# A change to a kernel

A Trainium2 kernel in raw Bass. Each change is traced through the code before it is run; then its result is given, and at the end why.

## The inputs

From the reference program:

~~~python
D_MODEL = 1024
BATCH = 1
SEQ = 1024
DEPTH = 2
N_MIXERS = 4
BLOCK = 128
CONV_K = 4
ROPE_THETA = 10000.0
EPS = 1e-6
LN_EPS = 1e-5
DEEPNORM_ALPHA = (2 * DEPTH) ** 0.25
DEEPNORM_BETA = (8 * DEPTH) ** -0.25
GDN_HEADS = 8
GDN_DK = 128
GDN_DV = 128
GDN_CHUNK = 64
GDN_QK = GDN_HEADS * GDN_DK
GDN_V = GDN_HEADS * GDN_DV
GDN_CONV = 2 * GDN_QK + GDN_V
GDN_IN = GDN_CONV + GDN_V + 2 * GDN_HEADS
SWA_HEADS = 16
SWA_KV_HEADS = 2
SWA_HD = 64
SWA_WINDOW = 128
SWA_Q = SWA_HEADS * SWA_HD
SWA_KV = SWA_KV_HEADS * SWA_HD
SWA_IN = SWA_Q + 2 * SWA_KV + SWA_Q
FOX_HEADS = 16
FOX_HD = 64
FOX_W = FOX_HEADS * FOX_HD
FOX_IN = 4 * FOX_W + FOX_HEADS
MLSTM_HEADS = 8
MLSTM_DQK = 64
MLSTM_DV = 128
MLSTM_CHUNK = 64
MLSTM_QKW = MLSTM_HEADS * MLSTM_DQK
MLSTM_V = MLSTM_HEADS * MLSTM_DV
MLSTM_IN = 2 * MLSTM_QKW + 3 * MLSTM_V + 2 * MLSTM_HEADS
kernel_name = "hybrid_interleaved_gdn_swa_fox_mlstm"
~~~

The reference program's inputs, by name, type and shape:

~~~text
x: float32 [1, 1024, 1024]
a_w_in: float32 [1, 1024, 4112]
a_conv: float32 [1, 4, 3072]
a_a_log: float32 [1, 8]
a_dt_bias: float32 [1, 8]
a_norm_g: float32 [1, 128]
a_w_out: float32 [1, 1024, 1024]
b_w_in: float32 [1, 1024, 2304]
b_sinks: float32 [1, 16]
b_w_out: float32 [1, 1024, 1024]
c_w_in: float32 [0, 1024, 4112]
c_f_bias: float32 [0, 16]
c_q_norm: float32 [0, 64]
c_k_norm: float32 [0, 64]
c_w_out: float32 [0, 1024, 1024]
d_w_in: float32 [0, 1024, 4112]
d_conv: float32 [0, 4, 1024]
d_gate_bias: float32 [0, 16]
d_norm_g: float32 [0, 128]
d_w_out: float32 [0, 1024, 1024]
ln_g: float32 [2, 1024]
ln_b: float32 [2, 1024]
~~~

## The kernel

This version passes the check below. Parts that the changes do not touch are left out, as marked.

~~~python
from contextlib import ExitStack
import numpy as np
import concourse.bass as bass
from concourse import mybir
F32 = mybir.dt.float32
F32R = mybir.dt.float32r
ALU = mybir.AluOpType
ACT = mybir.ActivationFunctionType
P = 128
SEQ = 1024
DM = 1024
NT = SEQ // P
NK = DM // P
HALF = 512
ALPHA = float(4 ** 0.25)
EPS = 1e-6
LN_EPS = 1e-5
NEG = -1e30
GH = 8
CONV_K = 4
QKV_TILES = 3 * GH
TILES = QKV_TILES + GH
GDN_IN = 4112
GATE_COL = 128 * TILES
QKV_GROUPS = 2 * QKV_TILES
SH = 16
HD = 64
KVH = 2
SWA_Z0 = 1280
SCALE = HD ** -0.5
UNITS = SH // 4 * NT
WR = 10
SLICES = 3 * NK
PASSES = 3
GROUP = NK * PASSES
STEP = 6
def plan(p):
    if p < GH:
        groups = list(range(6 * p, 6 * p + 6))
    elif p < GH + 2:
        groups = list(range(QKV_GROUPS + GH * (p - GH), QKV_GROUPS + GH * (p - GH + 1)))
    else:
        groups = []
    last = 2 * TILES - 2
    events = []
    for i, g in enumerate(groups):
        t0 = GROUP * i
        for q in range(0, GROUP, STEP):
            events.append((t0 + q, 0, ("mm", g, q)))
        end = t0 + GROUP - 0.5
        events.append((end, 1, ("end", g, 0)))
        if g % 2 == 0 and g // 2 + 1 < TILES:
            events.append((t0 + 4, 1, ("weights", g // 2 + 1, 0)))
            if g // 2 + 2 < TILES:
                events.append((t0 + 16, 1, ("fetch", g // 2 + 2, 0)))
        if g % 2 == 0 and g // 2 + 1 < TILES:
            events.append((t0 + 9, 1, ("low", g // 2 + 1, 0)))
        for k in range(5 if g < QKV_GROUPS else 2):
            if g < last:
                events.append((end + 0.2 + k * 4.2, 2, ("piece", g, k)))
            elif k == 0:
                events.append((end + 0.2, 2, ("piece", g, k)))
    slots = []
    if 0 <= p - 3 < GH:
        slots += [("OF", 0)]
    if 0 <= p - 1 < GH:
        slots += [("T", 0)]
    if 0 <= p - 3 < GH:
        slots += [("OS", 0)]
    if 0 <= p - 1 < GH:
        slots += [("T", 1)]
    if 0 <= p - 3 < GH:
        slots += [("OT", 0)]
    if 0 <= p - 1 < GH:
        slots += [("M", c) for c in range(NT + 1)]
    if 0 <= p - 2 < GH:
        slots += [("X", 0)] + [("L", i) for i in range(4)] + [(n, c) for c in range(NT) for n in "ABC"]
    span = GROUP * max(len(groups), 1)
    for i, (n, c) in enumerate(slots):
        events.append(((i + 0.5) * span / len(slots), 3, (n, c, 0)))
    events.sort(key=lambda e: (e[0], e[1]))
    out = [e[2] for e in events]
    if p == GH + 2:
        out += [("piece", last, 1), ("piece", last + 1, 1)]
    return [e for e in out]
PLANS = [plan(p) for p in range(GH + 3)]
class Link:
    def __init__(self, eng, sem):
        self.eng, self.sem, self.n = eng, sem, 0
    def next(self, ins):
        ins.then_inc(self.sem, 1)
        self.n += 1
    def wait(self):
        self.eng.wait_ge(self.sem, self.n)
def hybrid_trunk(nc, x, a_w_in, a_conv, a_a_log, a_dt_bias, a_norm_g, a_w_out, b_w_in, b_sinks, b_w_out,
                 ln_g, ln_b, rope_cos, rope_sin, out, stop=None):
    wa = a_w_in[0]
    wb = b_w_in[0]
    w_out = [a_w_out[0], b_w_out[0]]
    blocks_in = nc.dram_tensor("blocks_in", [2, NT * 4, 32, 32], F32).ap()
    blocks_out = nc.dram_tensor("blocks_out", [2, NT * 4, 32, 32], F32).ap()
    ctx = ExitStack()
    with ctx:
        def sem(name):
            return ctx.enter_context(nc.semaphore(name))
        def sbuf(stack, name, shape, dt=F32):
            return stack.enter_context(nc.sbuf_tensor(name, shape, dt))
        ps = ctx.enter_context(nc.psum_tensor("ps", [P, 8, HALF], F32))
# ... lines 109 to 112 left out
        st = ExitStack()
        qT = [sbuf(st, f"qT{i}", [P, SEQ]) for i in range(3)]
        kT = [sbuf(st, f"kT{i}", [P, SEQ]) for i in range(3)]
        vT = sbuf(st, "vT", [P, SEQ])
        k_dec = [sbuf(st, f"k_dec{i}", [P, NT, P]) for i in range(2)]
        v_tok = [sbuf(st, f"v_tok{i}", [P, NT, P]) for i in range(2)]
        aT = [sbuf(st, f"aT{i}", [P, NT, P]) for i in range(2)]
        nT = [sbuf(st, f"nT{i}", [P, NT, P]) for i in range(2)]
        xT = sbuf(st, "xT", [P, NT, P])
        o_tok = sbuf(st, "o_tok", [P, NT, P])
        o_flat = o_tok[:, :, :].rearrange("p a b -> p (a b)")
# ... lines 124 to 134 left out
        v_new = sbuf(st, "v_new", [P, P])
        decay = [sbuf(st, f"decay{i}", [P, P]) for i in range(2)]
        blocks = sbuf(st, "blocks", [32, 32, 32])
        rank1 = sbuf(st, "rank1", [32, 256])
        tri = sbuf(st, "tri", [P, P])
        causal = sbuf(st, "causal", [P, P])
        sc = {n: sbuf(st, "sc_" + n, [P, GH, NT]) for n in
              ("beta", "g", "gc", "exp", "nexp", "kdec", "elast", "ssk", "ssq", "cj", "ncj", "rk", "aq", "sso")}
# ... lines 143 to 145 left out
        sq_junk = sbuf(st, "sq_junk", [P, 2, P])
# ... lines 147 to 218 left out
        s_tr = sem("s_tr")
        s_sq = sem("s_sq")
        s_tev = sem("s_tev")
# ... lines 222 to 224 left out
        s_gcr = sem("s_gcr")
        s_dp = sem("s_dp")
        s_dt = sem("s_dt")
        s_kk = sem("s_kk")
        s_m = sem("s_m")
# ... lines 230 to 238 left out
        s_xl = sem("s_xl")
# ... lines 240 to 242 left out
        s_oq = sem("s_oq")
        s_y = sem("s_y")
        s_vnew = sem("s_vnew")
        s_su = sem("s_su")
        s_av = sem("s_av")
        s_state = sem("s_state")
        s_o = sem("s_o")
# ... lines 250 to 254 left out
        s_otev = sem("s_otev")
        s_out = sem("s_out")
        L = []
# ... lines 258 to 294 left out
        def bank_free(eng, g):
            if g < 0:
                eng.wait_ge(s_gev, g + 3)
            elif g < QKV_GROUPS:
                eng.wait_ge(s_evac, g + 1)
            else:
                eng.wait_ge(s_zt, g - QKV_GROUPS + 1)
        def channel_tile(w):
            return (w % 3) * GH + w // 3 if w < QKV_TILES else w
        @block.sync
        def _(sp):
# ... lines 306 to 312 left out
            for h in range(GH):
                sp.wait_ge(s_m, NT * (h + 1))
                for b in range(4):
                    sp.dma_start(blocks_in[h % 2].rearrange("(c b) j i -> b j c i", b=4)[b],
                                 nT[h % 2][32 * b:32 * b + 32, :, 32 * b:32 * b + 32]).then_inc(s_pin, 16)
                sp.wait_ge(s_pin, 64 * (h + 1))
                sp.dma_start(blocks[:, :, :], blocks_in[h % 2]).then_inc(s_pb, 16)
# ... lines 320 to 322 left out
                if h:
                    sp.wait_ge(s_y, NT * h)
                else:
                    sp.wait_ge(s_const, 12)
# ... lines 327 to 420 left out
        def _(pe):
# ... lines 422 to 433 left out
            for w in range(QKV_TILES):
                buf = (qT[0], kT[0], qT[1])[w // 8]
                mm = pe.transpose(ps[:, 2, CONV_K * w:CONV_K * (w + 1)], buf[0:CONV_K, (w % 8) * P:(w % 8 + 1) * P],
                                  ident[0:CONV_K, 0:CONV_K])
            mm.then_inc(s_ctr, 1)
            pe.wait_ge(s_xlo, 2 * NT)
            def project(g, q):
# ... lines 441 to 446 left out
                for i in range(q, q + STEP):
# ... lines 448 to 450 left out
                    mm = pe.matmul(ps[:, g % 2, :], lhs[:, k, :], rhs[:, k, HALF * b:HALF * (b + 1)],
                                   start=(i == 0), stop=(i == GROUP - 1))
                if q + STEP == GROUP:
                    mm.then_inc(s_group, 1)
            for g in (-2, -1):
                for q in range(0, GROUP, STEP):
                    project(g, q)
            pe.wait_ge(s_gev, 2)
            for c in range(NT):
                mm = pe.transpose(ps[:, 3, 16 * c:16 * (c + 1)], gates[:, c * P:(c + 1) * P], ident[0:16, 0:16])
            mm.then_inc(s_gtr, 1)
            pe.wait_ge(s_gd, 3)
            g_all = sc["g"][:, :, :].rearrange("p h c -> p (h c)")
            pe.matmul(ps[:, 3, 128:192], tri[:, :], g_all, start=True, stop=True)
            pe.matmul(ps[:, 3, 192:256], tri[:, P - 1:P].broadcast_to([P, P]), g_all,
                      start=True, stop=True).then_inc(s_gc, 1)
            def token_major(h, i):
                if i == 0:
                    pe.wait_ge(s_silu, 6 * (h + 1))
                    if h >= 2:
                        pe.wait_ge(s_vnew, NT * (h - 1))
                        pe.wait_ge(s_xl, 2 * (h - 1))
                    if h >= 3:
                        pe.wait_ge(s_otev, 2 * (h - 2))
                if 2 * h + i > 0:
                    pe.wait_ge(s_tev, 2 * h + i)
                for bank, src in ((6, qT[h % 3]), (7, kT[h % 3]), (5, vT)):
                    for c in range(4):
                        mm = pe.transpose(ps[:, bank, c * P:(c + 1) * P],
                                          src[:, (4 * i + c) * P:(4 * i + c + 1) * P], ident[:, :])
                mm.then_inc(s_tr, 1)
            def scores(h, c):
                if c == 0:
                    pe.wait_ge(s_tev, 2 * h + 2)
                else:
                    pe.wait_ge(s_dp, NT * h + c)
                pe.matmul(ps[:, 7, 0:P], sc["g"][:, h, c:c + 1].broadcast_to([P, P]), tri[:, :],
                          start=True, stop=True).then_inc(s_gcr, 1)
                if c >= 2:
                    pe.wait_ge(s_m, NT * h + c - 1)
                elif h >= 2:
                    if c == 0:
                        pe.wait_ge(s_state, 7 * (h - 1))
                    else:
                        pe.wait_ge(s_o, NT * (h - 1))
                elif h == 1:
                    pe.wait_ge(s_m, NT * h + c - 1)
                bank = (4, 2)[c % 2]
                cut = slice(c * P, (c + 1) * P)
                pe.matmul(ps[:, bank, 0:P], kT[h % 3][:, cut], kT[h % 3][:, cut], start=True, stop=True)
                pe.matmul(ps[:, bank, P:2 * P], kT[h % 3][:, cut], qT[h % 3][:, cut],
                          start=True, stop=True).then_inc(s_kk, 1)
            def level(h, i):
                n = nT[h % 2]
                if i == 0:
                    pe.wait_ge(s_xr, h + 1)
                    if h >= 1:
                        pe.wait_ge(s_otev, 2 * h)
                elif i == 1:
                    pe.wait_ge(s_ut, 2 * h + 1)
                    pe.wait_ge(s_dp, NT * min(h + 2, GH))
                elif i == 2:
                    pe.wait_ge(s_xl, 2 * h + 1)
                else:
                    pe.wait_ge(s_ut, 2 * h + 2)
                for c in range(NT):
                    if i == 0:
                        for a in (0, 64):
                            b = a + 32
                            mm = pe.matmul(ps[b:b + 32, 6, 32 * c:32 * c + 32], n[a:a + 32, c, b:b + 32],
                                           xr[a:a + 32, c, 0:32], start=True, stop=True)
                    elif i == 1:
                        for a in (0, 64):
                            b = a + 32
                            mm = pe.matmul(ps[a:a + 32, 7, 32 * c:32 * c + 32], uT[b:b + 32, c, 0:32],
                                           xT[b:b + 32, c, b:b + 32], start=True, stop=True)
                        mm = pe.matmul(ps[32:64, 7, 32 * c:32 * c + 32], xT[32:64, c, 32:64], uT[32:64, c, 0:32],
                                       start=True, stop=True)
                    elif i == 2:
                        mm = pe.matmul(ps[64:128, 6, 64 * c:64 * c + 64], n[0:64, c, 64:128], xr[0:64, c, 0:64],
                                       start=True, stop=True)
                    else:
                        mm = pe.matmul(ps[0:64, 7, 64 * c:64 * c + 64], uT[64:128, c, 0:64], xT[64:128, c, 64:128],
                                       start=True, stop=True)
                mm.then_inc(s_lv, 1)
            def with_state(h, c):
                if c == 0:
                    return
                cut = slice(c * P, (c + 1) * P)
                pe.wait_ge(s_state, 7 * h + c)
                pe.wait_ge(s_o, NT * h + c)
                pe.matmul(ps[:, 2, 0:P], kT[h % 3][:, cut], state[:, :], start=True, stop=True).then_inc(s_ks, 1)
                if 7 * h + c - 1 > 0:
                    pe.wait_ge(s_oq, 7 * h + c - 1)
                pe.matmul(ps[:, 3, 0:P], qT[h % 3][:, cut], state[:, :], start=True, stop=True).then_inc(s_qs, 1)
            def solve(h, c):
                if c == 0:
                    pe.wait_ge(s_xl, 2 * h + 2)
                    pe.wait_ge(s_vs, h + 1)
                    rhs = v_tok[h % 2][:, 0, :]
                else:
                    pe.wait_ge(s_resid, 7 * h + c)
                    rhs = resid[:, :]
                pe.matmul(ps[:, 5, 0:P], xT[:, c, :], rhs, start=True, stop=True).then_inc(s_y, 1)
            def update(h, c):
                pe.wait_ge(s_vnew, NT * h + c + 1)
                if c == 0:
                    pe.wait_ge(s_m, NT * min(h + 2, GH))
                if c < NT - 1:
                    pe.matmul(ps[:, 4, 0:P], k_dec[h % 2][:, c, :], v_new[:, :], start=True, stop=True)\
                      .then_inc(s_su, 1)
                pe.matmul(ps[:, 2, P:2 * P], aT[h % 2][:, c, :], v_new[:, :], start=True, stop=True)\
                  .then_inc(s_av, 1)
            def transpose_out(h):
                pe.wait_ge(s_oscaled, h + 1)
                pe.wait_ge(s_tev, 2 * min(h + 3, GH))
                for b in range(2):
                    for c in range(4):
                        mm = pe.transpose(ps[:, 5 + b, c * P:(c + 1) * P], o_tok[:, 4 * b + c, :], ident[:, :])
                    mm.then_inc(s_ot, 1)
            for p, events in enumerate(PLANS):
                for kind, a, b in events:
                    if kind == "mm":
                        project(a, b)
                    elif kind == "T":
                        token_major(p - 1, a)
                    elif kind == "OT":
                        transpose_out(p - 3)
                    elif kind == "M" and a < NT:
                        scores(p - 1, a)
                    elif kind == "L":
# ... lines 582 to 590 left out
                def turn(t):
                    pe.wait_ge(s["ln"], t + 1)
                    for b in range(2):
                        n = 2 * t + b
                        if n >= 4:
                            pe.wait_ge(s["xlo"], n - 3)
                        for k in range(4):
                            mm = pe.transpose(ps[:, 4 + n % 4, k * P:(k + 1) * P],
                                              tok[:, t, (4 * b + k) * P:(4 * b + k + 1) * P], ident[:, :])
                        mm.then_inc(s["xtr"], 1)
# ... lines 601 to 639 left out
            def turn_tokens(n):
                pe.wait_ge(q_rope, n + 1)
                if n >= 2:
                    pe.wait_ge(q_tev, n - 1)
                for c in range(2 if n < NT else 4):
                    mm = pe.transpose(ps[:, 2 + n % 2, c * P:(c + 1) * P], qr[:, n % 2, c * P:(c + 1) * P], ident[:, :])
                mm.then_inc(q_tr, 1)
# ... lines 647 to 653 left out
            def logits(u):
                jj, n = u // NT, u % NT
                if u >= 1:
                    pe.wait_ge(s_logit, u)
                for i in range(4):
                    r = 64 * (i % 2)
                    mm = pe.matmul(ps[:, 2 + i % 2, 256 * (i // 2):256 * (i // 2 + 1)],
                                   bT[r:r + 64, 2 * jj + i // 2, n * P:(n + 1) * P],
                                   kd[r:r + 64, jj // 2, n * P:(n + 2) * P], start=True, stop=True)
                mm.then_inc(s_s, 1)
# ... lines 664 to 678 left out
            def turn_probs(u):
                pe.wait_ge(s_norm, u + 1)
                for w, done in ((0, s_pe0), (1, s_pe1)):
                    if u >= 1:
                        pe.wait_ge(done, u)
                    for i in range(4):
                        mm = pe.transpose(ps[:, 4 + w, i * P:(i + 1) * P], logit[:, u % 2, i, w * P:(w + 1) * P],
                                          ident[:, :])
                    mm.then_inc(s_pt, 1)
# ... lines 688 to 710 left out
        def _(act):
            own = Link(act, s_act)
            def fetch(w):
                if w >= 0:
                    act.wait_ge(s_wlo, w + 1)
                if w < 0:
                    act.dma_start(w_raw[:, :, 0:16], wa_tiles[:, :, GATE_COL:GDN_IN]).then_inc(s_wraw, 16)
                else:
                    c0 = P * channel_tile(w)
                    act.dma_start(w_raw[:, :, :], wa_tiles[:, :, c0:c0 + P]).then_inc(s_wraw, 16)
            def high(w):
                act.wait_ge(s_wraw, 16 * (w + 2))
                if w >= 1:
                    act.wait_ge(s_group, 2 * w)
                act.activation(w_hi[w % 2][:, :, :], w_raw[:, :, :], ACT.Copy).then_inc(s_whi, 1)
            fetch(-1)
            act.wait_ge(s_const, 5)
            high(-1)
            for n in range(2 * NT):
                act.wait_ge(s_xtr, n + 1)
                t, b = n // 2, n % 2
                act.activation(act_hi[:, 4 * b:4 * b + 4, t * P:(t + 1) * P],
                               ps[:, 4 + n % 4, :].rearrange("p (k q) -> p k q", k=4), ACT.Copy).then_inc(s_xhi, 1)
                if n == 1:
                    fetch(0)
            high(0)
            fetch(1)
            for b in range(2):
                act.wait_ge(s_group, b + 1)
                act.activation(gates[:, HALF * b:HALF * (b + 1)], ps[0:16, b, :], ACT.Copy).then_inc(s_gev, 1)
            act.wait_ge(s_gd, 1)
            act.activation(gt[:, 4], gt[:, 0], ACT.Exp).then_inc(s_ga, 1)
# ... lines 743 to 747 left out
            act.wait_ge(s_gd, 6)
            act.activation(sc["exp"][:, :, :], sc["gc"][:, :, :], ACT.Exp).then_inc(s_ga, 1)
            act.activation(sc["kdec"][:, :, :], gt[:, 1], ACT.Exp).then_inc(s_ga, 1)
            act.activation(sc["elast"][:, :, :], gt[:, 0], ACT.Exp).then_inc(s_ga, 1)
            def evacuate(g):
                b = g % 2
                act.wait_ge(s_group, g + 3)
                if g >= QKV_GROUPS:
                    if g == QKV_GROUPS:
                        act.wait_ge(s_silu, QKV_GROUPS)
                    else:
                        act.wait_ge(s_zt, g - QKV_GROUPS)
                    act.activation(th[:, :], ps[:, b, :], ACT.Tanh, scale=0.5).then_inc(s_zth, 1)
                    return
                if g >= 2:
                    act.wait_ge(s_tap, g - 1)
                    act.wait_ge(s_halo, g // 2)
                if b:
                    act.wait_ge(s_evac, g)
                    act.activation(xs[:, 1, 0:CONV_K - 1], xs[:, 0, HALF:HALF + CONV_K - 1], ACT.Copy)\
                       .then_inc(s_halo, 1)
                act.activation(xs[:, b, CONV_K - 1:], ps[:, b, :], ACT.Copy).then_inc(s_evac, 1)
            def gate_tanh(g):
                act.wait_ge(s_tap, g + 1)
                if g:
                    act.wait_ge(s_silu, g)
                act.activation(th[:, :], conv[:, :], ACT.Tanh).then_inc(s_th, 1)
            def token_major(h, i):
                act.wait_ge(s_tr, 2 * h + i + 1)
                if h >= 2:
                    act.wait_ge(s_av, NT * (h - 1))
                for q in range(4):
                    c = 4 * i + q
                    kc = ps[:, 7, q * P:(q + 1) * P]
                    n = 2 * (NT * h + c)
                    if n >= 2:
                        act.wait_ge(s_sq, n - 1)
                    act.activation(sq_junk[:, 0, :], ps[:, 6, q * P:(q + 1) * P], ACT.Square,
                                   accum_out=sc["ssq"][:, h, c:c + 1]).then_inc(s_sq, 1)
                    if n >= 2:
                        act.wait_ge(s_sq, n)
                    act.activation(sq_junk[:, 1, :], kc, ACT.Square, accum_out=sc["ssk"][:, h, c:c + 1])\
                       .then_inc(s_sq, 1)
                    act.activation(k_dec[h % 2][:, c, :], kc, ACT.Copy, scale=sc["kdec"][:, h, c:c + 1])
                act.activation(v_tok[h % 2][:, 4 * i:4 * i + 4, :],
                               ps[:, 5, :].rearrange("p (c q) -> p c q", c=4), ACT.Copy).then_inc(s_tev, 1)
            def squares(h, c):
                act.wait_ge(s_o, NT * h + c + 1)
                if NT * h + c >= 2:
                    act.wait_ge(s_sso, NT * h + c - 1)
                act.activation(sso_junk[:, c % 2, :], o_tok[:, c, :], ACT.Square, accum_out=sc["sso"][:, h, c:c + 1])\
                   .then_inc(s_sso, 1)
            for p, events in enumerate(PLANS):
                h, r, o = p - 1, p - 2, p - 3
                for kind, a, b in events:
                    if kind == "end":
                        evacuate(a)
                    elif kind == "piece" and a < QKV_GROUPS and b == 3:
                        gate_tanh(a)
                    elif kind == "weights":
                        high(a)
                    elif kind == "fetch":
                        fetch(a)
                    elif kind == "T":
                        token_major(h, a)
                    elif kind == "OF":
                        act.wait_ge(s_of, o + 1)
                        act.activation(sc["sso"][:, o, :], sc["sso"][:, o, :], ACT.Sqrt).then_inc(s_fs, 1)
                    elif kind == "OT":
                        for q in range(2):
                            act.wait_ge(s_ot, 2 * o + q + 1)
                            act.activation(tok[:, o, HALF * q:HALF * (q + 1)], ps[:, 5 + q, :], ACT.Copy)\
                               .then_inc(s_otev, 1)
                    elif kind == "M":
                        if a == 1:
                            act.wait_ge(s_ak, h + 1)
                            act.activation(sc["rk"][:, h, :], sc["rk"][:, h, :], ACT.Sqrt).then_inc(s_rk, 1)
                        if a < NT:
                            act.wait_ge(s_dp, NT * h + a + 1)
                            act.activation(decay[a % 2][:, :], decay[a % 2][:, :], ACT.Exp).then_inc(s_dt, 1)
                    elif kind == "L" and a == 0:
                        act.wait_ge(s_lv, 4 * r + 1)
                        src = ps[:, 6, 0:256].rearrange("p (c j) -> p c j", c=NT)
                        act.activation(uT[32:64, :, 0:32], src[32:64], ACT.Copy)
                        act.activation(uT[96:128, :, 0:32], src[96:128], ACT.Copy).then_inc(s_ut, 1)
                    elif kind == "L" and a == 2:
                        act.wait_ge(s_lv, 4 * r + 3)
                        act.activation(uT[64:128, :, :], ps[64:128, 6, :].rearrange("p (c j) -> p c j", c=NT),
                                       ACT.Copy).then_inc(s_ut, 1)
                    elif kind == "A" and a >= 1:
                        act.wait_ge(s_qs, 7 * r + a)
                        act.activation(q_state[:, :], ps[:, 3, 0:P], ACT.Copy, scale=sc["exp"][:, r, a:a + 1])\
                           .then_inc(s_oq, 1)
                        squares(r, a - 1)
                    elif kind == "B":
                        act.wait_ge(s_y, NT * r + a + 1)
                        act.activation(v_new[:, :], ps[:, 5, 0:P], ACT.Copy, scale=sc["cj"][:, r, a:a + 1])\
                           .then_inc(s_vnew, 1)
                    elif kind == "C" and a == NT - 1:
                        squares(r, a)
            def out_stage(i):
                s = L[i]
                src = (tok, bT)[i]
                if i == 0:
                    act.wait_ge(s_group, 2 * TILES + 2)
                else:
                    act.wait_ge(z_group, 2 * NK)
                for k in range(NK):
                    if i == 0:
                        act.wait_ge(s_gated, 2 * (k + 1))
                    else:
                        act.wait_ge(s_bg, k + 1)
                    act.activation(act_hi[:, k, :], src[:, k, :], ACT.Copy).then_inc(s["ohi"], 1)
                    if k == 0:
                        act.wait_ge((s_gated, s_bg)[i], (2 * GH, NK)[i])
                    act.wait_ge(s["wr"][k % 2], 16 * (k // 2 + 1))
                    act.activation(wo_hi[:, k, :], wo_raw[:, k % 2, :], ACT.Copy).then_inc(s["wohi"], 1)
                def high_x(t):
                    for b in range(2):
                        n = 2 * t + b
                        act.wait_ge(s["xtr"], n + 1)
                        act.activation(act_hi[:, 4 * b:4 * b + 4, t * P:(t + 1) * P],
                                       ps[:, 4 + n % 4, :].rearrange("p (k q) -> p k q", k=4), ACT.Copy)\
                           .then_inc(s["xhi"], 1)
                for t in range(NT):
                    act.wait_ge(s["st"], t + 1)
                    act.activation(mv[:, t % 2, 3:4], mv[:, t % 2, 2:3], ACT.Sqrt).then_inc(s["sqrt"], 1)
                    if i == 0 and t >= 1:
                        high_x(t - 1)
                if i == 0:
# ... lines 878 to 882 left out
            def high_slice(n):
                w = 256 if n < NK else HALF
                act.wait_ge(q_raw[n % 2], 16 * (n // 2 + 1))
                if n >= WR:
                    act.wait_ge(q_group, NT * ((n - WR) // NK + 1))
                act.activation(ws_hi[:, n % WR, 0:w], ws_raw[:, n % 2, 0:w], ACT.Copy).then_inc(q_hi, 1)
            for n in range(WR):
                high_slice(n)
# ... lines 891 to 904 left out
            def high_gate(j):
                act.wait_ge(z_rawd, 16 * (j + 1))
                if j >= 2:
                    act.wait_ge(z_group, 2 * (j - 1))
                act.activation(z_hi[j % 2][:, :, :], z_raw[:, :, :], ACT.Copy).then_inc(z_his, 1)
            high_gate(0)
            for u in range(UNITS + 2):
# ... lines 912 to 924 left out
                if u < UNITS and u % 2:
                    g = u // 2
                    act.wait_ge(z_group, g + 1)
                    if g:
                        act.wait_ge(z_t, g)
                    act.activation(zt[:, :], ps[:, g % 2, :], ACT.Tanh, scale=0.5).then_inc(z_th, 1)
                if u % 4 == 1 and u // 4 + 1 < NK:
                    high_gate(u // 4 + 1)
            out_stage(1)
        @block.vector
        def _(dve):
            own = Link(dve, s_dve)
            def low(w):
                dve.wait_ge(s_whi, w + 2)
                dve.tensor_tensor(w_lo[w % 2][:, :, :], w_raw[:, :, :], w_hi[w % 2][:, :, :].bitcast(F32),
                                  ALU.subtract).then_inc(s_wlo, 1)
            low(-1)
            for n in range(2 * NT):
# ... lines 943 to 945 left out
                dve.tensor_tensor(act_lo[cut], ps[:, 4 + n % 4, :].rearrange("p (k q) -> p k q", k=4),
                                  act_hi[cut].bitcast(F32), ALU.subtract).then_inc(s_xlo, 1)
            low(0)
            dve.wait_ge(s_ctr, 1)
# ... lines 950 to 954 left out
            own.next(dve.tensor_tensor(gt[:, 1], lg[:, GH:2 * GH, :],
                                       bias2[:, 0, :].unsqueeze(2).broadcast_to([P, GH, NT]), ALU.add))
            dve.tensor_scalar(gt[:, 0], lg[:, 0:GH, :], -1.0, 80.0, ALU.mult, ALU.min).then_inc(s_gd, 1)
            own.wait()
            own.next(dve.tensor_scalar(gt[:, 2], gt[:, 1], -1.0, None, ALU.mult))
            own.wait()
            dve.tensor_tensor(gt[:, 3], gt[:, 1], gt[:, 2], ALU.min).then_inc(s_gd, 1)
            dve.wait_ge(s_ga, 3)
            own.next(dve.scalar_tensor_tensor(gt[:, 2], gt[:, 1], 0.0, gt[:, 6], ALU.max, ALU.add))
# ... lines 964 to 971 left out
            glp = ps[:, 3, 192:256].rearrange("p (h c) -> p h c", h=GH)
            dve.tensor_copy(sc["gc"][:, :, :], gcp).then_inc(s_gd, 1)
            dve.tensor_copy(gt[:, 0], glp).then_inc(s_gd, 1)
            dve.wait_ge(s_gd, 5)
            dve.tensor_tensor(gt[:, 1], gt[:, 0], sc["gc"][:, :, :], ALU.subtract).then_inc(s_gd, 1)
            dve.wait_ge(s_ga, 6)
            own.next(dve.tensor_scalar(sc["nexp"][:, :, :], sc["exp"][:, :, :], -1.0, None, ALU.mult))
            dve.wait_ge(s_cw, 1)
            def piece(g, k):
                w, b = g // 2, g % 2
                if g >= QKV_GROUPS:
# ... lines 983 to 990 left out
                    else:
                        dve.wait_ge(s_zt, z + 1)
                        dve.wait_ge(s_otev, 2 * (z // 2) + 2)
                        dst = tok[:, z // 2, HALF * b:HALF * (b + 1)]
                        dve.scalar_tensor_tensor(dst, zacc, norm_g[:, 0:1], dst, ALU.mult, ALU.mult)\
# ... lines 996 to 1014 left out
                else:
                    dve.wait_ge(s_th, g + 1)
                    kind = w % 3
                    if kind == 2:
                        if h >= 1:
                            dve.wait_ge(s_tr, 2 * h)
                        dst = vT
                    else:
                        if h >= 3:
                            dve.wait_ge(s_y, NT * (h - 2))
                        dst = (qT, kT)[kind][h % 3]
                    dve.scalar_tensor_tensor(dst[:, HALF * b:HALF * (b + 1)], th[:, :], 1.0, conv[:, :],
                                             ALU.add, ALU.mult).then_inc(s_silu, 1)
            def scalars(h):
                dve.wait_ge(s_tev, 2 * h + 2)
                dve.tensor_scalar(sc["rk"][:, h, :], sc["ssk"][:, h, :], EPS, None, ALU.add).then_inc(s_ak, 1)
                dve.wait_ge(s_ak, h + 1)
                own.next(dve.tensor_scalar(sc["ssk"][:, h, :], sc["ssk"][:, h, :], EPS, None, ALU.add))
                own.wait()
                own.next(dve.reciprocal(sc["ssk"][:, h, :], sc["ssk"][:, h, :]))
                own.next(dve.tensor_scalar(sc["aq"][:, h, :], sc["ssq"][:, h, :], EPS, P * EPS, ALU.add, ALU.mult))
                own.wait()
                own.next(dve.tensor_tensor(sc["cj"][:, h, :], sc["ssk"][:, h, :], sc["beta"][:, h, :], ALU.mult))
                own.wait()
                own.next(dve.tensor_scalar(sc["ncj"][:, h, :], sc["cj"][:, h, :], -1.0, None, ALU.mult))
            def exponents(h, c):
                dve.wait_ge(s_gcr, NT * h + c + 1)
                if NT * h + c >= 2:
                    dve.wait_ge(s_m, NT * h + c - 1)
                dve.scalar_tensor_tensor(decay[c % 2][:, :], ps[:, 7, 0:P], sc["gc"][:, h, c:c + 1], causal[:, :],
                                         ALU.subtract, ALU.min).then_inc(s_dp, 1)
            def matrices(h, c):
                dve.wait_ge(s_dt, NT * h + c + 1)
                dve.wait_ge(s_kk, NT * h + c + 1)
                bank = (4, 2)[c % 2]
                if c == 0:
                    own.wait()
                own.next(dve.scalar_tensor_tensor(nT[h % 2][:, c, :], ps[:, bank, 0:P], sc["ncj"][:, h, c:c + 1],
                                                  decay[c % 2][:, :], ALU.mult, ALU.mult))
                dve.tensor_tensor(aT[h % 2][:, c, :], ps[:, bank, P:2 * P], decay[c % 2][:, :], ALU.mult)\
                   .then_inc(s_m, 1)
            for p, events in enumerate(PLANS):
                h, r, o = p - 1, p - 2, p - 3
                for kind, a, b in events:
                    if kind == "piece":
                        piece(a, b)
                    elif kind == "low":
                        low(a)
                    elif kind == "OF":
                        dve.wait_ge(s_sso, NT * (o + 1))
                        dve.scalar_tensor_tensor(sc["sso"][:, o, :], sc["sso"][:, o, :], 1.0 / P, sc["aq"][:, o, :],
                                                 ALU.mult, ALU.add).then_inc(s_of, 1)
                    elif kind == "OS":
                        dve.wait_ge(s_fs, o + 1)
                        own.next(dve.reciprocal(sc["aq"][:, o, :], sc["sso"][:, o, :]))
                        own.wait()
                        dve.tensor_tensor(o_tok[:, :, :], o_tok[:, :, :],
                                          sc["aq"][:, o, :].unsqueeze(2).broadcast_to([P, NT, P]), ALU.mult)\
                           .then_inc(s_oscaled, 1)
                    elif kind == "M":
# ... lines 1075 to 1080 left out
                        if a == NT:
                            dve.wait_ge(s_rk, h + 1)
                            dve.tensor_tensor(v_tok[h % 2][:, :, :], v_tok[h % 2][:, :, :],
                                              sc["rk"][:, h, :].unsqueeze(2).broadcast_to([P, NT, P]), ALU.mult)\
                               .then_inc(s_vs, 1)
                    elif kind == "X":
# ... lines 1087 to 1091 left out
                        dve.transpose(xr[32:64, :, 32:64], xT[32:64, :, 32:64])
                        dve.transpose(xr[64:96, :, 0:32], xT[64:96, :, 64:96]).then_inc(s_xr, 1)
                    elif kind == "L" and a == 1:
                        dve.wait_ge(s_lv, 4 * r + 2)
                        src = ps[:, 7, 0:256].rearrange("p (c j) -> p c j", c=NT)
                        dve.tensor_copy(xT[0:32, :, 32:64], src[0:32])
                        dve.tensor_copy(xT[64:96, :, 96:128], src[64:96])
                        dve.tensor_copy(xr[32:64, :, 0:32], src[32:64]).then_inc(s_xl, 1)
                    elif kind == "L" and a == 3:
                        dve.wait_ge(s_lv, 4 * r + 4)
                        dve.tensor_copy(xT[0:64, :, 64:128], ps[0:64, 7, :].rearrange("p (c j) -> p c j", c=NT))\
                           .then_inc(s_xl, 1)
                    elif kind == "A" and a >= 1:
                        dve.wait_ge(s_ks, 7 * r + a)
                        if a == 1:
                            dve.wait_ge(s_vs, r + 1)
                        dve.scalar_tensor_tensor(resid[:, :], ps[:, 2, 0:P], sc["nexp"][:, r, a:a + 1],
                                                 v_tok[r % 2][:, a, :], ALU.mult, ALU.add).then_inc(s_resid, 1)
                    elif kind == "C":
                        if a < NT - 1:
                            dve.wait_ge(s_su, 7 * r + a + 1)
                            if a == 0:
                                dve.tensor_copy(state[:, :], ps[:, 4, 0:P]).then_inc(s_state, 1)
                            else:
                                dve.wait_ge(s_state, 7 * r + a)
                                dve.scalar_tensor_tensor(state[:, :], state[:, :], sc["elast"][:, r, a:a + 1],
                                                         ps[:, 4, 0:P], ALU.mult, ALU.add).then_inc(s_state, 1)
                        dve.wait_ge(s_av, NT * r + a + 1)
                        if a == 0:
                            dve.tensor_copy(o_tok[:, 0, :], ps[:, 2, P:2 * P]).then_inc(s_o, 1)
                        else:
                            dve.wait_ge(s_oq, 7 * r + a)
                            dve.tensor_tensor(o_tok[:, a, :], ps[:, 2, P:2 * P], q_state[:, :], ALU.add)\
                               .then_inc(s_o, 1)
            def out_stage(i):
                s = L[i]
# ... lines 1128 to 1136 left out
                def low_x(t):
                    for b in range(2):
                        n = 2 * t + b
                        dve.wait_ge(s["xhi"], n + 1)
                        cut = (slice(None), slice(4 * b, 4 * b + 4), slice(t * P, (t + 1) * P))
                        dve.tensor_tensor(act_lo[cut], ps[:, 4 + n % 4, :].rearrange("p (k q) -> p k q", k=4),
                                          act_hi[cut].bitcast(F32), ALU.subtract).then_inc(s["xlo"], 1)
                dve.wait_ge(s["params"], 32)
                for t in range(NT):
# ... lines 1146 to 1183 left out
            def low_slice(n):
                w = 256 if n < NK else HALF
                dve.wait_ge(q_hi, n + 1)
                dve.tensor_tensor(ws_lo[:, n % WR, 0:w], ws_raw[:, n % 2, 0:w], ws_hi[:, n % WR, 0:w].bitcast(F32),
                                  ALU.subtract).then_inc(q_lo, 1)
# ... lines 1189 to 1222 left out
            def low_gate(j):
                dve.wait_ge(z_his, j + 1)
                dve.tensor_tensor(z_lo[j % 2][:, :, :], z_raw[:, :, :], z_hi[j % 2][:, :, :].bitcast(F32),
                                  ALU.subtract).then_inc(z_los, 1)
# ... lines 1227 to 1296 left out
_INS = ["x", "a_w_in", "a_conv", "a_a_log", "a_dt_bias", "a_norm_g", "a_w_out", "b_w_in", "b_sinks", "b_w_out",
        "ln_g", "ln_b"]
def rope_tables():
    half = HD // 2
    inv = np.float32(10000.0) ** (-np.arange(half, dtype=np.float32) / np.float32(half))
    ang = np.arange(SEQ, dtype=np.float32)[:, None] * inv[None, :]
    cos, sin = np.cos(ang), np.sin(ang)
    return (np.concatenate([cos, cos], axis=1).astype(np.float32),
            np.concatenate([-sin, sin], axis=1).astype(np.float32))
def kernel(**inputs):
# ... lines 1307 to 1312 left out
    for name, a in named:
        arrays[f"in_{name}"] = a
        args.append(nc.dram_tensor(f"in_{name}", a.shape, mybir.dt.from_np(a.dtype), kind="ExternalInput").ap())
    args.append(nc.dram_tensor("out_0", (1, SEQ, DM), F32, kind="ExternalOutput").ap())
# ... lines 1317 to 1320 left out
~~~

## The check

Each version is built for the chip and then run in the instruction-level simulator with its race detector on. The run must end, and the outputs must be finite and agree with the reference within bounds. A version can fail by a data race, a semaphore race, a deadlock, NaN or inf, wrong values, a read of memory that it has not written, or a refusal by the build. The simulator fills memory that was never written with NaN and refuses most reads of bytes that still belong to an earlier tile.

## Change 1, to the kernel above

~~~diff
--- before.py
+++ after.py
@@ -34,6 +34,11 @@
 PASSES = 3
 GROUP = NK * PASSES
 STEP = 6
+AT_OUT = (0.0, 0.03, 0.06)
+AT_INVERSE, AT_INVERSE_STEP = 0.12, 0.02
+AT_TOKEN, AT_TOKEN_STEP = (0.21, 0.29), 0.018
+AT_MATRIX, AT_MATRIX_STEP = 0.37, 0.02
+AT_SCAN, AT_SCAN_STEP = 0.22, 0.0326
 def plan(p):
     if p < GH:
         groups = list(range(6 * p, 6 * p + 6))
@@ -60,29 +65,25 @@
                 events.append((end + 0.2 + k * 4.2, 2, ("piece", g, k)))
             elif k == 0:
                 events.append((end + 0.2, 2, ("piece", g, k)))
+    span = GROUP * max(len(groups), 1)
     slots = []
     if 0 <= p - 3 < GH:
-        slots += [("OF", 0)]
+        slots += [(AT_OUT[0], ("OF", 0)), (AT_OUT[1], ("OS", 0)), (AT_OUT[2], ("OT", 0))]
     if 0 <= p - 1 < GH:
-        slots += [("T", 0)]
-    if 0 <= p - 3 < GH:
-        slots += [("OS", 0)]
-    if 0 <= p - 1 < GH:
-        slots += [("T", 1)]
-    if 0 <= p - 3 < GH:
-        slots += [("OT", 0)]
-    if 0 <= p - 1 < GH:
-        slots += [("M", c) for c in range(NT + 1)]
+        for i in range(2):
+            slots += [(AT_TOKEN[i], ("T", i))]
+            slots += [(AT_TOKEN[i] + AT_TOKEN_STEP * (q + 0.5), ("TA", 4 * i + q)) for q in range(4)]
+        slots += [(AT_MATRIX + AT_MATRIX_STEP * c, ("M", c)) for c in range(NT + 1)]
     if 0 <= p - 2 < GH:
-        slots += [("X", 0)] + [("L", i) for i in range(4)] + [(n, c) for c in range(NT) for n in "ABC"]
-    span = GROUP * max(len(groups), 1)
-    for i, (n, c) in enumerate(slots):
-        events.append(((i + 0.5) * span / len(slots), 3, (n, c, 0)))
+        slots += [(AT_INVERSE + AT_INVERSE_STEP * i, ("L", i - 1) if i else ("X", 0)) for i in range(5)]
+        slots += [(AT_SCAN + AT_SCAN_STEP * (3 * c + i), ("ABC"[i], c) ) for c in range(NT) for i in range(3)]
+    for at, (n, c) in slots:
+        events.append((at * span, 3, (n, c, 0)))
     events.sort(key=lambda e: (e[0], e[1]))
     out = [e[2] for e in events]
     if p == GH + 2:
         out += [("piece", last, 1), ("piece", last + 1, 1)]
-    return [e for e in out]
+    return out
 PLANS = [plan(p) for p in range(GH + 3)]
 class Link:
     def __init__(self, eng, sem):
@@ -467,11 +468,10 @@
             def token_major(h, i):
                 if i == 0:
                     pe.wait_ge(s_silu, 6 * (h + 1))
+                    if h >= 1:
+                        pe.wait_ge(s_xl, 2 * h)
                     if h >= 2:
-                        pe.wait_ge(s_vnew, NT * (h - 1))
-                        pe.wait_ge(s_xl, 2 * (h - 1))
-                    if h >= 3:
-                        pe.wait_ge(s_otev, 2 * (h - 2))
+                        pe.wait_ge(s_otev, 2 * (h - 1))
                 if 2 * h + i > 0:
                     pe.wait_ge(s_tev, 2 * h + i)
                 for bank, src in ((6, qT[h % 3]), (7, kT[h % 3]), (5, vT)):
@@ -480,25 +480,18 @@
                                           src[:, (4 * i + c) * P:(4 * i + c + 1) * P], ident[:, :])
                 mm.then_inc(s_tr, 1)
             def scores(h, c):
-                if c == 0:
-                    pe.wait_ge(s_tev, 2 * h + 2)
-                else:
-                    pe.wait_ge(s_dp, NT * h + c)
-                pe.matmul(ps[:, 7, 0:P], sc["g"][:, h, c:c + 1].broadcast_to([P, P]), tri[:, :],
+                n = NT * h + c
+                if n >= 2:
+                    pe.wait_ge(s_dp, n - 1)
+                row = ps[:, 3, P * (2 + c % 2):P * (3 + c % 2)]
+                pe.matmul(row, sc["g"][:, h, c:c + 1].broadcast_to([P, P]), tri[:, :],
                           start=True, stop=True).then_inc(s_gcr, 1)
-                if c >= 2:
-                    pe.wait_ge(s_m, NT * h + c - 1)
-                elif h >= 2:
-                    if c == 0:
-                        pe.wait_ge(s_state, 7 * (h - 1))
-                    else:
-                        pe.wait_ge(s_o, NT * (h - 1))
-                elif h == 1:
-                    pe.wait_ge(s_m, NT * h + c - 1)
+                if n >= 2:
+                    pe.wait_ge(s_m, n - 1)
                 bank = (4, 2)[c % 2]
                 cut = slice(c * P, (c + 1) * P)
-                pe.matmul(ps[:, bank, 0:P], kT[h % 3][:, cut], kT[h % 3][:, cut], start=True, stop=True)
-                pe.matmul(ps[:, bank, P:2 * P], kT[h % 3][:, cut], qT[h % 3][:, cut],
+                pe.matmul(ps[:, bank, 2 * P:3 * P], kT[h % 3][:, cut], kT[h % 3][:, cut], start=True, stop=True)
+                pe.matmul(ps[:, bank, 3 * P:4 * P], kT[h % 3][:, cut], qT[h % 3][:, cut],
                           start=True, stop=True).then_inc(s_kk, 1)
             def level(h, i):
                 n = nT[h % 2]
@@ -508,7 +501,7 @@
                         pe.wait_ge(s_otev, 2 * h)
                 elif i == 1:
                     pe.wait_ge(s_ut, 2 * h + 1)
-                    pe.wait_ge(s_dp, NT * min(h + 2, GH))
+                    pe.wait_ge(s_tev, 2 * (h + 1))
                 elif i == 2:
                     pe.wait_ge(s_xl, 2 * h + 1)
                 else:
@@ -551,11 +544,11 @@
                 else:
                     pe.wait_ge(s_resid, 7 * h + c)
                     rhs = resid[:, :]
-                pe.matmul(ps[:, 5, 0:P], xT[:, c, :], rhs, start=True, stop=True).then_inc(s_y, 1)
+                pe.matmul(ps[:, 3, P:2 * P], xT[:, c, :], rhs, start=True, stop=True).then_inc(s_y, 1)
             def update(h, c):
                 pe.wait_ge(s_vnew, NT * h + c + 1)
-                if c == 0:
-                    pe.wait_ge(s_m, NT * min(h + 2, GH))
+                if c == 0 and h >= 1:
+                    pe.wait_ge(s_o, NT * h)
                 if c < NT - 1:
                     pe.matmul(ps[:, 4, 0:P], k_dec[h % 2][:, c, :], v_new[:, :], start=True, stop=True)\
                       .then_inc(s_su, 1)
@@ -563,7 +556,7 @@
                   .then_inc(s_av, 1)
             def transpose_out(h):
                 pe.wait_ge(s_oscaled, h + 1)
-                pe.wait_ge(s_tev, 2 * min(h + 3, GH))
+                pe.wait_ge(s_tev, 2 * min(h + 2, GH))
                 for b in range(2):
                     for c in range(4):
                         mm = pe.transpose(ps[:, 5 + b, c * P:(c + 1) * P], o_tok[:, 4 * b + c, :], ident[:, :])
@@ -772,25 +765,26 @@
                 if g:
                     act.wait_ge(s_silu, g)
                 act.activation(th[:, :], conv[:, :], ACT.Tanh).then_inc(s_th, 1)
-            def token_major(h, i):
-                act.wait_ge(s_tr, 2 * h + i + 1)
-                if h >= 2:
-                    act.wait_ge(s_av, NT * (h - 1))
-                for q in range(4):
-                    c = 4 * i + q
-                    kc = ps[:, 7, q * P:(q + 1) * P]
-                    n = 2 * (NT * h + c)
-                    if n >= 2:
-                        act.wait_ge(s_sq, n - 1)
-                    act.activation(sq_junk[:, 0, :], ps[:, 6, q * P:(q + 1) * P], ACT.Square,
-                                   accum_out=sc["ssq"][:, h, c:c + 1]).then_inc(s_sq, 1)
-                    if n >= 2:
-                        act.wait_ge(s_sq, n)
-                    act.activation(sq_junk[:, 1, :], kc, ACT.Square, accum_out=sc["ssk"][:, h, c:c + 1])\
-                       .then_inc(s_sq, 1)
-                    act.activation(k_dec[h % 2][:, c, :], kc, ACT.Copy, scale=sc["kdec"][:, h, c:c + 1])
-                act.activation(v_tok[h % 2][:, 4 * i:4 * i + 4, :],
-                               ps[:, 5, :].rearrange("p (c q) -> p c q", c=4), ACT.Copy).then_inc(s_tev, 1)
+            def token_major(h, c):
+                i, q = c // 4, c % 4
+                if q == 0:
+                    act.wait_ge(s_tr, 2 * h + i + 1)
+                    if h >= 2:
+                        act.wait_ge(s_av, NT * (h - 1))
+                kc = ps[:, 7, q * P:(q + 1) * P]
+                n = 2 * (NT * h + c)
+                if n >= 2:
+                    act.wait_ge(s_sq, n - 1)
+                act.activation(sq_junk[:, 0, :], ps[:, 6, q * P:(q + 1) * P], ACT.Square,
+                               accum_out=sc["ssq"][:, h, c:c + 1]).then_inc(s_sq, 1)
+                if n >= 2:
+                    act.wait_ge(s_sq, n)
+                act.activation(sq_junk[:, 1, :], kc, ACT.Square, accum_out=sc["ssk"][:, h, c:c + 1])\
+                   .then_inc(s_sq, 1)
+                act.activation(k_dec[h % 2][:, c, :], kc, ACT.Copy, scale=sc["kdec"][:, h, c:c + 1])
+                if q == 3:
+                    act.activation(v_tok[h % 2][:, 4 * i:4 * i + 4, :],
+                                   ps[:, 5, :].rearrange("p (c q) -> p c q", c=4), ACT.Copy).then_inc(s_tev, 1)
             def squares(h, c):
                 act.wait_ge(s_o, NT * h + c + 1)
                 if NT * h + c >= 2:
@@ -808,7 +802,7 @@
                         high(a)
                     elif kind == "fetch":
                         fetch(a)
-                    elif kind == "T":
+                    elif kind == "TA":
                         token_major(h, a)
                     elif kind == "OF":
                         act.wait_ge(s_of, o + 1)
@@ -841,7 +835,7 @@
                         squares(r, a - 1)
                     elif kind == "B":
                         act.wait_ge(s_y, NT * r + a + 1)
-                        act.activation(v_new[:, :], ps[:, 5, 0:P], ACT.Copy, scale=sc["cj"][:, r, a:a + 1])\
+                        act.activation(v_new[:, :], ps[:, 3, P:2 * P], ACT.Copy, scale=sc["cj"][:, r, a:a + 1])\
                            .then_inc(s_vnew, 1)
                     elif kind == "C" and a == NT - 1:
                         squares(r, a)
@@ -1041,7 +1035,7 @@
                 dve.wait_ge(s_gcr, NT * h + c + 1)
                 if NT * h + c >= 2:
                     dve.wait_ge(s_m, NT * h + c - 1)
-                dve.scalar_tensor_tensor(decay[c % 2][:, :], ps[:, 7, 0:P], sc["gc"][:, h, c:c + 1], causal[:, :],
+                dve.scalar_tensor_tensor(decay[c % 2][:, :], ps[:, 3, P * (2 + c % 2):P * (3 + c % 2)], sc["gc"][:, h, c:c + 1], causal[:, :],
                                          ALU.subtract, ALU.min).then_inc(s_dp, 1)
             def matrices(h, c):
                 dve.wait_ge(s_dt, NT * h + c + 1)
@@ -1049,9 +1043,9 @@
                 bank = (4, 2)[c % 2]
                 if c == 0:
                     own.wait()
-                own.next(dve.scalar_tensor_tensor(nT[h % 2][:, c, :], ps[:, bank, 0:P], sc["ncj"][:, h, c:c + 1],
+                own.next(dve.scalar_tensor_tensor(nT[h % 2][:, c, :], ps[:, bank, 2 * P:3 * P], sc["ncj"][:, h, c:c + 1],
                                                   decay[c % 2][:, :], ALU.mult, ALU.mult))
-                dve.tensor_tensor(aT[h % 2][:, c, :], ps[:, bank, P:2 * P], decay[c % 2][:, :], ALU.mult)\
+                dve.tensor_tensor(aT[h % 2][:, c, :], ps[:, bank, 3 * P:4 * P], decay[c % 2][:, :], ALU.mult)\
                    .then_inc(s_m, 1)
             for p, events in enumerate(PLANS):
                 h, r, o = p - 1, p - 2, p - 3
~~~

### Trace

1. Hunks in order.
 - Constants `AT_*`: fractions of a pass's span.
 - `plan`: OF/OS/OT, T, new TA (0..7), M, X/L and A/B/C slots get fixed times; the sort is kept.
 - PE `token_major`: waits now `s_xl >= 2h` and `s_otev >= 2(h-1)`; the `s_vnew` wait goes. Banks 5, 6, 7.
 - PE `scores`: row moves from bank 7 to bank 3, columns 256:384 / 384:512 by `c % 2`; kk/kq move to columns 256:512 of banks 4/2; waits become `s_dp >= n-1`, `s_m >= n-1`.
 - `level` 1: `s_tev >= 2(h+1)` in place of `s_dp`.
 - `solve`: output from bank 5 to bank 3, 128:256.
 - `update`: `s_o >= 8h` in place of `s_m`.
 - `transpose_out`: `s_tev >= 2*min(h+2, GH)`.
 - ACT `token_major` split per c; ACT B reads bank 3; DVE `exponents` and `matrices` read the new columns.

2. Plan order. For p=2, span = 24*6 = 144: X .12, L0..L3 .14 to .20, T0 .21, TA0..3 .219 to .273, T1 .29, TA4..7 .299 to .353, M0..M8 .37 to .53, A0 .22, C0 .2852, C7 .9698. All are below 1, and every engine uses the same list. Could an event wait on a later one? T1 needs `s_tev` 2h+1, given at TA3 (.273). `scalars` needs 2h+2, given at TA7 (.353), and M0 is at .37. B0 (.2526) needs `s_vs` of r, given by M8 in the previous pass. `scores` n needs dp of n-2 and m of n-2; lines 1075 to 1080, which place `exponents` and `matrices`, are left out. The printed waits contain no backward edge.

3. Last passes. p=8 and p=9 have span 192. p=10 has only OF, OS, OT with o=7, then the two appended pieces. z=14,15 need `s_otev >= 16`, met by OT of p=10 placed before those pieces. z=12,13 need 14, met by OT of o=6 at .06 in p=9. No hang appears here.

4. Banks 5 to 7. T of head h waits `s_xl >= 2h`: both DVE copies for every head below h, hence level 3's bank 7 has been read. The ACT read of bank 6 after level 2 precedes level 3 by `s_ut >= 2h+2`. `s_otev >= 2(h-1)` covers OT up to head h-2, which is o in the same pass, placed at .06. For h=7: 14 and 12. Level 1 of r waits `s_tev >= 2(r+1)`, the previous pass's head. `transpose_out(o)` waits tokens of head o+1, also the previous pass. Solve has left bank 5, so dropping `s_vnew` loses nothing.

5. SBUF reuse. `k_dec[h % 2]` and `v_tok[h % 2]` are rewritten after `s_av >= 8(h-1)` at q==0 of both halves. `vT` for head h is written after `s_tr >= 2h`; T1 at .29 precedes the kind-2 pieces near .83. `qT`/`kT` still wait `s_y >= 8(h-2)`. C0 rewrites `o_tok` chunk 0 only after `s_av` from a matmul later on PE than the OT transposes, and the Trainium skill (TensorE) says matmuls complete in program order. `decay` keeps `s_m >= n-1`. `sq_junk` keeps its `s_sq` waits.

6. Byte ranges in bank 3: qs 0:128, y 128:256, rows 256:512. Row n reuses the half of n-2 after `s_dp >= n-1`. Solve c reuses y after the chain `s_resid` from `s_ks`, whose matmul followed `s_o >= 8h+c`, itself behind the previous `s_vnew`; for c=0 the preceding `update(h-1, 7)` waited on `s_vnew`. By bytes nothing is left unordered. Banks 2 and 4: av and su at c=0 follow `s_o >= 8h` and the last state; kk/kq have columns 256:512 to themselves under `s_m`. Bytes close here too.

7. Accumulation bits: each moved matmul has `start=True, stop=True` and stands alone, so clearing a whole bank's bits breaks no open group. Operands are legal: 128 columns of F32, PSUM read by ACT or DVE only, and one PSUM tensor per DVE instruction.

8. Are the banks, as opposed to bytes, ordered? Take p=1, h=0. `scores(0,0)` writes 256:384 of bank 3 and increments `s_gcr` to 1. `exponents(0,0)` then reads those columns on DVE. `scores(0,1)` has n=1, so neither `if n >= 2` wait applies: PE may write 384:512 of bank 3 during that read. At n=2 the wait is `s_dp >= 1`, which covers dp 0 but not dp 1; PE writes half 0 while DVE may read half 1. The old `pe.wait_ge(s_dp, NT * h + c)` forced that read to finish. At n=63 the wait is 62, so dp 62 is open again.

9. Does another semaphore close it? Between rows n and n+1 PE waits only on `s_m >= n-1`, reached by matrices n-2, ahead of the DVE's read of row n. Other events between M slots may delay PE but impose no edge on dp n in pass 1, where there is no scan. Nothing orders the pair.

10. The scan adds more. From p=2, `scores(h,c)` writes bank 3 while ACT may read `ps[:, 3, 0:P]` for `q_state` or `ps[:, 3, P:2 * P]` for `v_new`; PE waits on neither. DVE reads a row while ACT reads qs. In bank 4, `update` writes 0:128 while `matrices` may read 256:512. Bank 2 has the same with ks/av against odd c.

11. What that means on the chip: the Trainium skill (PSUM) says two engines on one bank and quadrant at once raise `PSUM_COLLISION`, disjoint columns included, and it asks for guarding by bank, not by address. All these operands span 128 partitions, so all four quadrants meet. In the printed code before the change, row, y and kk each had a wait that kept the bank to one user.

12. Weighing. Order of events, bytes, buffers, bits and counts all close. The remaining fault is unordered access by two engines to one bank, first in bank 3 at the second `scores` of pass 1, and certain to lack an edge whatever the schedule. The check names a bank conflict as a data race. Whether the race detector works by bank or by bytes decides it; by bytes this version would pass. The forecast is a PSUM bank conflict on bank 3 between PE's row write and DVE's `exponents` read.

Verdict before the run: it fails with a data race (chance of passing: 40 in 100).

### Result

The version failed with a data race.

~~~text
PsumBankConflict: PSUM bank conflict (core 0): DVE READ(ps) and the earlier PE WRITE(ps) both use PSUM bank 3, partitions 0-31, and nothing orders them: the earlier instruction is PE instruction #378 and engine DVE is only synchronized with PE instructions through #369.
Prior Instruction I-1766 :  PE Matmult out=[dt.float32@ps_set+1920:[[4096, 128], [1, 128]]] in=[dt.float32@tri_set:[[128, 128], [1, 128]], dt.float32@sc_g_set+1:[[64, 128], [0, 128]]] start_tensor_calc=True stop_tensor_calc=True tile_size=(128, 128) tile_position=(0, 0)  update:S[s_gcr]++1
Current Instruction I-10179 : DVE TensorScalarPtr wait:S[s_gcr]>=1 out=[dt.float32@decay0_set:[[128, 128], [1, 128]]] in=[dt.float32@ps_set+1792:[[4096, 128], [1, 128]], dt.float32@sc_gc_set:[[64, 128], [1, 1]], dt.float32@causal_set:[[128, 128], [1, 128]]] op0=AluOpType.subtract reverse0=False op1=AluOpType.min reverse1=False apply_transpose=False is_tensor_scalar_addr=False is_scalar_tensor_tensor=True is_tensor_tensor_scan=False negate_second_output=False  update:S[s_dp]++1
~~~

## Trying a fix

Step 8 found this fault. In bank 3 (elements 1536 to 2047), `ps_set+1920` is the second row, written by PE #378; `ps_set+1792` is the first, read after `s_gcr>=1`, which orders PE only through #369. Step 10's scan and matrix conflicts need separate banks too.

~~~diff
--- before.py
+++ after.py
@@ -482,12 +482,14 @@
             def scores(h, c):
                 n = NT * h + c
-                if n >= 2:
-                    pe.wait_ge(s_dp, n - 1)
-                row = ps[:, 3, P * (2 + c % 2):P * (3 + c % 2)]
+                if c == 0:
+                    pe.wait_ge(s_tev, 2 * h + 2)
+                else:
+                    pe.wait_ge(s_dp, n)
+                row = ps[:, 7, P * (2 + c % 2):P * (3 + c % 2)]
                 pe.matmul(row, sc["g"][:, h, c:c + 1].broadcast_to([P, P]), tri[:, :],
                           start=True, stop=True).then_inc(s_gcr, 1)
                 if n >= 2:
                     pe.wait_ge(s_m, n - 1)
-                bank = (4, 2)[c % 2]
+                bank = (5, 6)[c % 2]
                 cut = slice(c * P, (c + 1) * P)
                 pe.matmul(ps[:, bank, 2 * P:3 * P], kT[h % 3][:, cut], kT[h % 3][:, cut], start=True, stop=True)
@@ -545,5 +547,5 @@
                     pe.wait_ge(s_resid, 7 * h + c)
                     rhs = resid[:, :]
-                pe.matmul(ps[:, 3, P:2 * P], xT[:, c, :], rhs, start=True, stop=True).then_inc(s_y, 1)
+                pe.matmul(ps[:, 4, P:2 * P], xT[:, c, :], rhs, start=True, stop=True).then_inc(s_y, 1)
             def update(h, c):
                 pe.wait_ge(s_vnew, NT * h + c + 1)
@@ -836,5 +838,5 @@
                     elif kind == "B":
                         act.wait_ge(s_y, NT * r + a + 1)
-                        act.activation(v_new[:, :], ps[:, 3, P:2 * P], ACT.Copy, scale=sc["cj"][:, r, a:a + 1])\
+                        act.activation(v_new[:, :], ps[:, 4, P:2 * P], ACT.Copy, scale=sc["cj"][:, r, a:a + 1])\
                            .then_inc(s_vnew, 1)
                     elif kind == "C" and a == NT - 1:
@@ -1036,10 +1038,10 @@
                 if NT * h + c >= 2:
                     dve.wait_ge(s_m, NT * h + c - 1)
-                dve.scalar_tensor_tensor(decay[c % 2][:, :], ps[:, 3, P * (2 + c % 2):P * (3 + c % 2)], sc["gc"][:, h, c:c + 1], causal[:, :],
+                dve.scalar_tensor_tensor(decay[c % 2][:, :], ps[:, 7, P * (2 + c % 2):P * (3 + c % 2)], sc["gc"][:, h, c:c + 1], causal[:, :],
                                          ALU.subtract, ALU.min).then_inc(s_dp, 1)
             def matrices(h, c):
                 dve.wait_ge(s_dt, NT * h + c + 1)
                 dve.wait_ge(s_kk, NT * h + c + 1)
-                bank = (4, 2)[c % 2]
+                bank = (5, 6)[c % 2]
                 if c == 0:
                     own.wait()
~~~

Rows take bank 7 with each read awaited; kk/kq take banks 5 and 6 after `s_tev` and under `s_m`. The scan alone keeps banks 2, 3 and 4, and y joins su, which `s_vnew` and `s_state` separate. Later levels and output transposes follow the DVE reads through `s_xr` and `s_oscaled`. Every new wait looks backward in the plan. The left-out dispatch of `exponents` and `matrices`, or a buffer race that the first fault hid, is the remaining risk; a pass is likely. Chance of passing: 82 in 100.

The patched version passed the check.

The pass confirms the patched version in the simulator; it was not run on a chip. The patch cures the fault, giving up the row's double buffering in time: PE again waits for the preceding read, though the fixed schedule stays. "Step 10's scan and matrix conflicts need separate banks too" is too strong, since waits could also separate them. The bank moves for kk/kq and y were not tested alone. The printed code shows no other place to mend.

## Why change 1 failed

The rule is per bank, as the Trainium skill's PSUM page has it: two engines on one bank and quadrant collide, disjoint columns included. Before the change, `pe.wait_ge(s_dp, NT * h + c)` made PE wait for the preceding row's read, and at c = 0 `s_tev` freed bank 7 from the token reads.

On a chip, any overlap raises `PSUM_COLLISION` and can give wrong data; whether this pair overlaps in time is not run.

The trace in hindsight. Step 8 decided it, with the exact pair and the missing wait; step 11 supplied the bank rule. Steps 9 and 10 hold too. One sentence of step 12 went beyond the printed check, which lists a data race and does not mention banks; the result bears it out and settles the doubt: the detector goes by bank. Step 10's further conflicts were not reported, and the patched version has none of them. At least one was missed: `solve` writing bank 3 while ACT reads it for `q_state`, since `s_resid` says nothing of that read. The patched version removes it by moving y to bank 4. Step 2 rested partly on left-out lines 1075 to 1080.

To carry over. When a change packs two buffers into different columns of one PSUM bank and relaxes a wait to double-buffer depth, check that any two accesses by different engines to that bank, reads as well as writes, are still ordered one way or the other wherever they share a 32-partition quadrant, whatever their columns.
